# A change to a kernel

A Trainium2 kernel in raw Bass. Each change is traced through the code before it is run; then its result is given, and at the end why.

## The inputs

From the reference program:

~~~python
D_MODEL = 1024
BATCH = 1
SEQ = 2048
DEPTH = 1
D_MIX = D_MODEL
D_POOL = D_MIX // 2
POOL_WINDOWS = (2, 4, 8, 16)
N_POOL_GROUPS = len(POOL_WINDOWS)
POOL_GROUP_DIM = D_POOL // N_POOL_GROUPS
D_ATTN = D_MIX - D_POOL
HEAD_DIM = 64
N_HEADS = D_ATTN // HEAD_DIM
Q_BLOCK = 128
D_FF = ((8 * D_MODEL // 3 + 127) // 128) * 128
CONV_WIDTH = 3
EPS = 1e-6
D_IN_PROJ = D_POOL + 3 * D_ATTN
kernel_name = "hymba_pool_stickbreaking_convffn"
_drawn_inputs = setup_inputs
def setup_inputs(seed: int = 0) -> dict:
    key = jax.random.key(seed)
    ks = jax.random.split(key, 20)
    f32 = jnp.float32
    def nrm(k, shape, scale):
        return jax.random.normal(k, shape, f32) * scale
    def gain(k, n):
        return 1.0 + 0.05 * jax.random.normal(k, (DEPTH, n), f32)
    return {
        "x": jax.random.normal(ks[0], (BATCH, SEQ, D_MODEL), f32),
        "norm_mix_pre": gain(ks[1], D_MODEL),
        "w_in": nrm(ks[2], (DEPTH, D_MODEL, D_IN_PROJ), D_MODEL ** -0.5),
        "w_pool": nrm(ks[3], (DEPTH, N_POOL_GROUPS, POOL_GROUP_DIM, POOL_GROUP_DIM), POOL_GROUP_DIM ** -0.5),
        "pool_scale": gain(ks[4], D_POOL),
        "attn_scale": gain(ks[5], D_ATTN),
        "w_out": nrm(ks[6], (DEPTH, D_MIX, D_MODEL), D_MIX ** -0.5),
        "norm_mix_post": gain(ks[7], D_MODEL),
        "norm_ffn_pre": gain(ks[8], D_MODEL),
        "w_up": nrm(ks[9], (DEPTH, D_MODEL, 2 * D_FF), D_MODEL ** -0.5),
        "conv_w": nrm(ks[10], (DEPTH, CONV_WIDTH, 2 * D_FF), CONV_WIDTH ** -0.5),
        "conv_b": nrm(ks[11], (DEPTH, 2 * D_FF), 0.01),
        "w_down": nrm(ks[12], (DEPTH, D_FF, D_MODEL), D_FF ** -0.5),
        "norm_ffn_post": gain(ks[13], D_MODEL),
    }
def setup_inputs(seed=0):
    import zlib
    import numpy as np
    out = dict(_drawn_inputs(seed))
    spreads = {}
    factors = {'conv_b': 7.054}
    for name, (base, spread) in spreads.items():
        noise = np.random.default_rng([zlib.crc32(name.encode()), seed]).standard_normal(out[name].shape)
        drawn = base * np.exp(spread * noise) if base else spread * noise
        out[name] = __import__('jax').numpy.asarray(drawn.astype(out[name].dtype))
    for name, factor in factors.items():
        out[name] = (out[name] * factor).astype(out[name].dtype)
    return out
~~~

## The kernel

This version passes the check below. Parts that the changes do not touch are left out, as marked.

~~~python
from contextlib import ExitStack
import concourse.bass as bass
from concourse import mybir
F32 = mybir.dt.float32
F32R = mybir.dt.float32r
ALU = mybir.AluOpType
ACT = mybir.ActivationFunctionType
AX = mybir.AxisListType
P = 128
BANK = 512
EPS = 1e-6
MASKED_SCORE = -1e30
POOL_WINDOWS = (2, 4, 8, 16)
HEAD_DIM = 64
# ... lines 15 to 20 left out
def freed(step, ring=LEAD, lead=LEAD):
# ... lines 22 to 24 left out
class Names:
    def __init__(self, nc, stack):
        self.nc, self.stack, self.made = nc, stack, []
    def sb(self, name, shape, dtype=F32, side="left"):
        return self.stack.enter_context(self.nc.sbuf_tensor(name, shape, dtype, side=side))
    def pad(self, side):
        base, top = -(-self.nc.sbuf_base // UNIT) * UNIT, self.nc.sbuf_top // UNIT * UNIT
        room = (ROW_OFFSET - base if side == "left" else top - ROW_OFFSET) % ROW
        if room:
            self.sb(f"pad_{side}{base}", [P, room // 4], side=side)
    def ps(self, name, shape, dtype=F32):
        return self.stack.enter_context(self.nc.psum_tensor(name, shape, dtype))
    def sem(self, name):
        self.made.append(self.stack.enter_context(self.nc.semaphore(name)))
        return self.made[-1]
    def sems(self, name, n):
        return [self.sem(f"{name}{i}") for i in range(n)]
def as_f32(tile):
    return tile.bitcast(F32)
def phase_values(nc, a, c, s, hT, w_first, wv_rest, w_split, v_stored, bridge):
# ... lines 45 to 47 left out
    with ExitStack() as stack:
# ... lines 49 to 51 left out
        gain = n.sb("gain", [P, d])
        wv_hi, wv_lo = n.sb("wv_hi", [P, kc, d_v], F32R), n.sb("wv_lo", [P, kc, d_v], F32R)
        squares = bridge[:, 3, :].bitcast(mybir.dt.bfloat16)
        stat = n.sb("stat", [P, 2, 4])
        rows = n.sb("rows", [P, 6, P])
# ... lines 57 to 76 left out
        with nc.Block() as block:
            @block.sync
            def _(sp):
# ... lines 80 to 85 left out
                def load_wv(i):
                    first, end, place = places[i]
# ... lines 88 to 123 left out
            def _(act):
                def statistics(t):
# ... lines 126 to 131 left out
                    act.activation(stat[:, slot, 1:2], stat[:, slot, 0:1], ACT.Sqrt, scale=1.0 / d,
                                   bias=c["eps"][:, 0:1]).then_inc(root_done, 1)
# ... lines 134 to 142 left out
                def wv_half(k):
                    load, place = wv_of(k)
# ... lines 145 to 202 left out
                        dve.tensor_copy(c["cols"][:, 0:4 * n_conv + 8], cols_ps[:, 0:4 * n_conv + 8])
# ... lines 204 to 246 left out
def head_loads(s, tiles, heads, tiles_of, pair, e):
    q_hi, q_lo, k_both, v_both = tiles_of
    half = slice(e * HEAD_DIM, (e + 1) * HEAD_DIM)
    moves = []
    for part in range(2):
        rows = slice(part * HEAD_DIM, (part + 1) * HEAD_DIM)
        moves.append((as_f32(k_both[rows, :]), s["qk"][pair + heads // 2, part, half, :]))
        for hi_lo, to in enumerate((q_hi, q_lo)):
# ... lines 255 to 260 left out
def phase_projections(nc, a, c, s, hT, w_first, w_split, v_stored, bridge, pooling_rows, first_head, qk_out):
# ... lines 262 to 264 left out
    with ExitStack() as stack:
        n = Names(nc, stack)
        pool_out = n.sb("pool_out", [P, 2, BANK])
        w_hi, w_lo = ([w_split[i], n.sb(f"w_{x}1", [P, kc, P], F32R)] for i, x in enumerate(("hi", "lo")))
        w_f = [w_first, n.sb("w_f1", [P, kc, P])]
        rows = pooling_rows[:, :]
# ... lines 271 to 287 left out
        with nc.Block() as block:
            @block.sync
            def _(sp):
# ... lines 291 to 299 left out
                def store(b):
                    for j in range(groups):
                        sp.wait_ge(qk_read, b * groups + j + 1)
                        sp.dma_start(s["qk"][b, 0, :, j * BANK:(j + 1) * BANK], as_f32(qk_hi[:, j % 2, :])).then_inc(qk_out[j % 2], 16)
                        sp.dma_start(s["qk"][b, 1, :, j * BANK:(j + 1) * BANK], as_f32(qk_lo[:, j % 2, :])).then_inc(qk_out[j % 2], 16)
# ... lines 305 to 333 left out
            def _(act):
# ... lines 335 to 341 left out
                def copy_group(g):
                    for j in range(groups):
                        count = g * groups + j
# ... lines 345 to 348 left out
                def half_qk(i, e):
                    for j in range(groups):
                        count = (i * 2 + e) * groups + j
# ... lines 352 to 367 left out
            def _(dve):
# ... lines 369 to 376 left out
                steps = [0]
# ... lines 378 to 386 left out
                for b, window in enumerate(POOL_WINDOWS):
                    for t in range(pad):
                        last = dve.memset(ramp[:, t:t + 1], 1.0 / min(t + 1, window))
# ... lines 390 to 404 left out
                def split_qk(i, e):
                    for j in range(groups):
                        count = (i * 2 + e) * groups + j
# ... lines 408 to 452 left out
def phase_attention(nc, a, c, s, wide, bridge, retired, first_head, qk_out, mixed_out, mix_start):
# ... lines 454 to 456 left out
    scale = HEAD_DIM ** -0.5
# ... lines 458 to 470 left out
    with ExitStack() as stack:
# ... lines 472 to 500 left out
        def steps(eng, step):
# ... lines 502 to 532 left out
        with nc.Block() as block:
            @block.sync
            def _(sp):
# ... lines 536 to 540 left out
                def store_head(pair, e, first=0, end=tiles):
                    sp.wait_ge(o_read, done((pair * 2 + e) * tiles + (end - 1), lead))
                    row, cols = (pair * 2 + e) * HEAD_DIM, slice(first * P, end * P)
                    sp.dma_start(s["merged"][bass.ds(a["d_pool"] + row, HEAD_DIM), cols], mixed[e][0:HEAD_DIM, cols]).then_inc(mixed_out[e], 16)
                    sp.dma_start(s["attn_low"][bass.ds(row, HEAD_DIM), cols], mixed[e][HEAD_DIM:P, cols]).then_inc(mixed_out[e], 16)
                def load_first_merged(t):
                    cols = slice(t * P, (t + 1) * P)
# ... lines 548 to 608 left out
            def _(pool):
# ... lines 610 to 625 left out
                    pool.tensor_tensor(merged[:, n_pool:, :], merged[:, n_pool:, :], mix_start["low"][t], ALU.add).then_inc(first_whole, 1)
# ... lines 627 to 630 left out
                def step(i, u, behind):
# ... lines 632 to 637 left out
                    if behind(weight_lag):
# ... lines 639 to 645 left out
                        at = col(q, key) + 1
# ... lines 647 to 650 left out
            def _(dve):
# ... lines 652 to 659 left out
                    dve.tensor_tensor(mix_start["lo"], mix_start["merged"][0], as_f32(mix_start["hi"]), ALU.subtract)
# ... lines 661 to 664 left out
                def step(i, u, behind):
# ... lines 666 to 674 left out
                    if u < total:
# ... lines 676 to 688 left out
                        at = col(q, key)
# ... lines 690 to 708 left out
            def _(pe):
# ... lines 710 to 735 left out
                def values(i, u, t):
                    e, q, key, w, first, last = units[u]
# ... lines 738 to 762 left out
def phase_mix(nc, a, c, s, wide, bridge, up_start, mixed_out, mix_start):
# ... lines 764 to 768 left out
    with ExitStack() as stack:
# ... lines 770 to 785 left out
        stat = n.sb("stat_mix", [P, 2, 12])
# ... lines 787 to 802 left out
        def steps(eng, step, after_loop=2):
# ... lines 804 to 816 left out
        with nc.Block() as block:
            @block.sync
            def _(sp):
# ... lines 820 to 829 left out
                def store_x(t, slot, pair):
                    def store(block, operand, sem):
                        sp.dma_start(s["x7"][operand][:, :, bass.ts(pair, P)], x8[:, block, :, :]).then_inc(sem, 16)
# ... lines 833 to 921 left out
            def _(act):
# ... lines 923 to 926 left out
                def root(out, in_, width, sem):
                    act.activation(out, in_, ACT.Sqrt, scale=1.0 / width, bias=c["eps"][:, 0:1]).then_inc(sem, 1)
# ... lines 929 to 985 left out
            def _(dve):
# ... lines 987 to 1003 left out
                def step(t, slot, uses):
# ... lines 1005 to 1007 left out
                    if is_tile(t):
                        dve.wait_ge(roots_done, done(t))
                        dve.reciprocal(stat[:, slot, 2:4], stat[:, slot, 0:2]).then_inc(recips_done, 1)
                    if is_tile(t - 1):
                        dve.wait_ge(mix_root, done(t - 1))
                        dve.reciprocal(stat[:, 1 - slot, 6:7], stat[:, 1 - slot, 5:6]).then_inc(mix_recip, 1)
                        dve.wait_ge(mix_recip, done(t - 1))
                        dve.scalar_tensor_tensor(out=mix[1 - slot][:, :], in0=mix[1 - slot][:, :], scalar=stat[:, 1 - slot, 6:7],
                                                 in1=gains[:, 0, :], op0=ALU.mult, op1=ALU.mult).then_inc(y_done, 1)
                    if isinstance(t, int) and t == tiles:
                        dve.wait_ge(y_done, done(t - 1))
# ... lines 1019 to 1023 left out
                    if is_tile(t - 1):
                        dve.wait_ge(x2_root, done(t - 1))
                        dve.reciprocal(stat[:, 1 - slot, 9:10], stat[:, 1 - slot, 8:9]).then_inc(x2_recip, 1)
                        dve.wait_ge(x2_recip, done(t - 1))
                        dve.wait_ge(turned, freed(t - 1))
                        dve.scalar_tensor_tensor(out=hn[1 - slot][:, :], in0=xt[1 - slot][:, :], scalar=stat[:, 1 - slot, 9:10],
                                                 in1=gains[:, 1, :], op0=ALU.mult, op1=ALU.mult).then_inc(hn_done, 1)
                    if is_tile(t):
                        dve.wait_ge(pool_scaled, done(t))
                        dve.wait_ge(mix_mm_done, done(t))
                        dve.scalar_tensor_tensor(out=mix[slot][:, :], in0=attn_ps[:, :], scalar=stat[:, slot, 3:4], in1=mix[slot][:, :],
                                                 op0=ALU.mult, op1=ALU.add).then_inc(mix_done, 1)
                    if is_tile(t + 2) and not (isinstance(t, int) and t >= tiles - 2):
                        whole(t + 2, slot, uses + 1)
                def right_low(operand, count):
                    dve.wait_ge(start_hi_done, count)
                    dve.tensor_tensor(up_start["x_lo"][operand], as_f32(up_start["x_lo"][operand]), as_f32(up_start["x_hi"][operand]), ALU.subtract)
                def left_low(i, source, count):
                    dve.wait_ge(start_hi_done, count)
# ... lines 1043 to 1048 left out
            def _(pe):
                for sem in (ss_done, pool_mm_done, mix_mm_done, turned):
                    pe.sem_inc(sem, LEAD)
# ... lines 1052 to 1069 left out
                def part_product(part, t, slot):
                    t_hi, t_lo = halves_of(t, slot)
                    bank, sem, free = ((pool_ps, pool_mm_done, pool_scaled), (attn_ps, mix_mm_done, mix_done))[part]
                    pe.wait_ge(free, freed(t, 1))
                    for k in range(n_pool):
                        row = part * n_pool + k
                        for j, (m, w) in enumerate(((t_hi, w_hi), (t_hi, w_lo), (t_lo, w_hi))):
                            for half in range(d // BANK):
                                cols = slice(half * BANK, (half + 1) * BANK)
                                mm = pe.matmul(bank[:, cols], m[:, row, :], w[half][:, row, :],
# ... lines 1080 to 1092 left out
                steps(pe, step)
DOWN_PASSES = (("a11", "b11", False, 0, 8), ("a12", "b21", True, 0, 8), ("s1", "t1", False, 0, 8), ("s4", "b22", True, 0, 8),
               ("s2", "t2", False, 0, 8), ("s3", "t3", True, 0, 8), ("a22", "t4", True, 0, 4), ("a22", "t4", True, 4, 8))
F_OPERANDS = ("a11", "a12", "a22", "s1", "s2", "s3", "s4")
def f_sums(pool, f, f_sum, sem, first):
# ... lines 1098 to 1100 left out
    pool.tensor_tensor(s3, a11, a21, ALU.subtract).then_inc(sem, 1)
    pool.wait_ge(sem, first + 1)
    pool.tensor_tensor(s2, s1, a11, ALU.subtract).then_inc(sem, 1)
    pool.wait_ge(sem, first + 3)
    pool.tensor_tensor(s4, a12, s2, ALU.subtract).then_inc(sem, 1)
F_SUM_ORDER = ((0, "s1"), (2, "s3"), (1, "s2"), (3, "s4"))
def phase_down(nc, a, c, s, out, down, bridge):
    seq, d = a["seq"], a["d"]
# ... lines 1109 to 1117 stand in the diff
        n = Names(nc, stack)
# ... lines 1119 to 1124 stand in the diff
        x2 = [n.sb(f"x2_{i}", [P, d]) for i in range(4)]
# ... lines 1126 to 1135 stand in the diff
        (gain_in, half_done, split_done, t_done, k_done, tile_done, act_evac, dve_evac, sq_done, bias_done,
         root_done, recip_done, gained, y_done) = (n.sem(x) for x in names)
        f_out, s_out, f_sum_done = down["f_out"], down["s_out"], down["f_sum_done"]
        last_tap, last_conv, last_f = (n.sem(x) for x in ("last_tap", "last_conv", "last_f"))
        w_rows = a["w_down"][0].rearrange("(k two p) n -> k two p n", two=2, p=P)
        def token_tile(half, t):
            return (t // 4) * 8 + 4 * half + t % 4
# ... lines 1143 to 1165 stand in the diff
                count_t += DOWN_PASSES[p][1] in made
                sums_made[g] = count_t
            else:
                sums_made[g] = t4_made[k]
            behind = g - t4_lag - first_step[4]
            if 0 <= behind < n_k:
# ... lines 1172 to 1178 stand in the diff
            if k == n_k - 1:
                eng.wait_ge(tile_done, tiles_before[p + 1])
            else:
                eng.wait_ge(k_done, p * (n_k - 1) + k + 1)
        def tile_ended(eng, p, t):
            eng.wait_ge(tile_done, tiles_before[p] + t - DOWN_PASSES[p][3] + 1)
        def moved_by_act(p, t):
            return n_t * p + t + 1
        def moved_by_dve(p, t):
            return n_t * (min(p, 6) - 2) + t + 1
        with nc.Block() as block:
            @block.sync
            def _(sp):
                for sem in y_out:
                    sp.sem_inc(sem, 16)
                def load(g):
                    p, k = steps[g]
                    left, right, _, first, end = DOWN_PASSES[p]
                    slot, rows = g % ring, w_rows[k]
                    place, columns = left_of(g)
                    if g >= ring:
                        product_ended(sp, user_before(g))
                    if p == 1 and k == 0:
                        sp.wait_ge(f_out[1], stored(units // 2, 32))
# ... lines 1203 to 1209 stand in the diff
                        block = {"b11": rows[0, :, 0:BANK], "b21": rows[1, :, 0:BANK], "b22": rows[1, :, BANK:]}[right]
                        sp.dma_start(b_f[slot][:, 0, :], block).then_inc(b_in[slot], 16)
                    elif right == "t1":
                        sp.dma_start(b_f[slot][:, :, :].rearrange("p h n -> p (h n)"), rows[0]).then_inc(b_in[slot], 16)
                    elif right == "t2":
                        sp.dma_start(b_f[slot][:, 0, :], rows[1, :, BANK:]).then_inc(b_in[slot], 16)
                    elif right == "t3":
                        sp.dma_start(b_f[slot][:, 0, :], rows[1, :, BANK:]).then_inc(b_in[slot], 16)
                        sp.dma_start(b_f[slot][:, 1, :], rows[0, :, BANK:]).then_inc(b_in[slot], 16)
                    if p == 4:
                        if k >= len(b4_f):
                            sp.wait_ge(t_done, t4_made[k - len(b4_f)])
                        sp.dma_start(b4_f[k % len(b4_f)], rows[1, :, 0:BANK]).then_inc(b4_in[k % len(b4_f)], 16)
                def load_x2(half, t):
                    place, uses = t % 4, half * (n_t // 4) + t // 4
                    sp.wait_ge(y_out[place], stored(uses))
                    sp.dma_start(x2[place][:, :], s["x2"][token_tile(half, t)]).then_inc(x2_in[place], 16)
                def store(half, t):
                    sp.wait_ge(y_done, half * n_t + t + 1)
                    sp.dma_start(out_tiles[token_tile(half, t)], x2[t % 4][:, :]).then_inc(y_out[t % 4], 16)
                def store_last_f():
                    sp.wait_ge(last_f, 1)
                    for half, operand in enumerate(("a12", "a22")):
                        sp.dma_start(s["f7"][F_OPERANDS.index(operand), n_k - 1][:, BANK:],
                                     down["f"][1][:, half * BANK:(half + 1) * BANK]).then_inc(f_out[1], 16)
                    for k, (i, operand) in enumerate(F_SUM_ORDER):
                        sp.wait_ge(f_sum_done, 4 * (units // 2) + k + 1)
                        sp.dma_start(s["f7"][F_OPERANDS.index(operand), n_k - 1][:, BANK:], down["f_sum"][:, i, :]).then_inc(s_out, 16)
                for g in (1, 2):
                    load(g)
# ... lines 1240 to 1246 stand in the diff
                        load_x2(0, k)
                    if p == 5 and k >= 5:
                        store(0, k - 5)
                    if p == 5 and 6 <= k < 10:
                        load_x2(0, k - 2)
                    if p == 6 and k < 2:
# ... lines 1253 to 1264 stand in the diff
                    sp.wait_ge(sem, stored(2 * n_t // 4))
            @block.gpsimd
            def _(pool):
                pool.wait_ge(last_f, 1)
                f_sums(pool, down["f"], down["f_sum"], f_sum_done, 4 * (units // 2))
                pool.wait_ge(gain_in, 16)
                def weights(g):
                    p, k = steps[g]
                    right, slot = DOWN_PASSES[p][1], g % ring
                    pool.wait_ge(b_in[slot], b_loads[g])
                    if right == "t2":
                        pool.wait_ge(split_done, both_halves(first_step[2] + k))
                    x, y = {"t1": (b_f[slot][:, 1, :], b_f[slot][:, 0, :]), "t3": (b_f[slot][:, 0, :], b_f[slot][:, 1, :])}.get(
                        right, (b_f[slot][:, 0, :], t_sum[:, k, :]))
                    to = b_f[slot][:, 0, :] if right == "t3" else t_sum[:, k, :]
                    pool.tensor_tensor(to, x, y, ALU.subtract).then_inc(t_done, 1)
                def weights_t4(k):
# ... lines 1282 to 1290 stand in the diff
                def gain_first(t):
                    pool.wait_ge(dve_evac, moved_by_dve(6, t))
                    pool.tensor_tensor(c2[:, t, 0:BANK], last[:, t % 4, :], gain[:, 0:BANK], ALU.mult).then_inc(gained, 1)
                for g, (p, k) in enumerate(steps):
                    if DOWN_PASSES[p][1] in made and p < 6:
# ... lines 1296 to 1303 stand in the diff
                for t in range(n_t // 2, n_t):
                    gain_second(t)
                for t in range(n_t):
                    gain_first(t)
            @block.scalar
# ... lines 1309 to 1322 stand in the diff
                    act.activation(to, ps[t][:, :], ACT.Copy).then_inc(act_evac, 1)
                def square(rows, into, count):
                    act.wait_ge(sq_done, count)
                    act.activation(junk[:, 0:rows.shape[-1]], rows, ACT.Square, accum_out=into).then_inc(sq_done, 1)
# ... lines 1327 to 1350 stand in the diff
                    if g:
                        half(g)
# ... lines 1353 to 1358 stand in the diff
                        second_rows_half(k - 1)
                    if p == 7 and 1 <= k < 5:
                        second_rows(k - 1)
                for t in range(4, n_t):
                    second_rows(t)
            @block.vector
# ... lines 1365 to 1376 stand in the diff
                    to, other = {2: (second, first), 3: (c1[:, t, BANK:], first), 4: (c1[:, t, BANK:], c1[:, t, BANK:]),
                                 5: (second, second)}.get(p, (last[:, t % 4, :], first))
                    if p == 2:
                        dve.wait_ge(act_evac, moved_by_act(0, t))
                    elif p == 4:
                        dve.wait_ge(dve_evac, moved_by_dve(3, t))
                    elif p == 5:
# ... lines 1384 to 1397 stand in the diff
                                             op0=ALU.mult, op1=ALU.add).then_inc(y_done, 1)
                def last_value_conv():
                    conv, cols, taps = down["conv"][1], down["cols"], down["taps"]
                    for i, (back, kind) in enumerate(((1, 2), (2, 1))):
                        if i == 0:
                            dve.wait_ge(last_tap, 1)
                        else:
                            dve.wait_ge(last_conv, 1)
                        dve.scalar_tensor_tensor(out=conv, in0=cols[:, 1, 2 - back:2 - back + 2 * BANK], scalar=taps[:, 1, kind, 1, :],
                                                 in1=conv, op0=ALU.mult, op1=ALU.add).then_inc(last_conv, 1)
                def last_f_product():
# ... lines 1409 to 1411 left out
                    dve.tensor_tensor(down["f"][1], down["conv"][0], down["conv"][1], ALU.mult).then_inc(last_f, 1)
                last_value_conv()
                for g, (p, k) in enumerate(steps):
# ... lines 1415 to 1418 left out
                    if k == 0 and 3 <= p <= 5:
                        for t in range(n_t):
                            move(p - 1, t)
                    if k == 0 and p == 6:
                        for t in range(4):
                            move(5, t)
                    if 1 <= k < 5 and p == 6:
                        move(5, k + 3)
                    if k == 0 and p == 7:
                        for t in range(4):
# ... lines 1429 to 1457 stand in the diff
                    for t in range(first, end):
                        if k == 0 and 1 <= p <= 2:
                            pe.wait_ge(act_evac, moved_by_act(p - 1, t))
                        elif k == 0 and p >= 3:
                            pe.wait_ge(dve_evac, moved_by_dve(min(p, 6) - 1, t))
# ... lines 1463 to 1471 stand in the diff
def phase_up(nc, a, c, s, bridge, up_start, down):
    kc, seq = a["kc"], a["seq"]
    half, span = kc // 2, 2 * BANK
    n_ff = a["n_ff2"] // 2
    parts = seq // span
    units = parts * n_ff
    with ExitStack() as stack:
        n = Names(nc, stack)
# ... lines 1480 to 1487 left out
        w_f = [up_start["w_f"], bridge[:, :, :].rearrange("p a (b n) -> p (a b) n", n=P).rearrange("p (h k) n -> p h k n", h=2)]
        rest = [n.sb(f"wu_{x}1", [P, 4, half, P], F32R) for x in ("hi", "lo")]
# ... lines 1490 to 1492 left out
        cols, taps = down["cols"], down["taps"]
# ... lines 1494 to 1499 left out
        gate_even, value_last, gate_odd_ps, value_chain = (
            [n.ps(f"{x}{i}", [P, BANK]) for i in range(2)] for x in ("gate_even_ps", "value_odd_ps", "gate_odd_ps", "value_chain_ps"))
        w_in_, x_in = n.sems("wu_in", 2), n.sems("x7_in", 7)
# ... lines 1503 to 1510 left out
        columns = c["cols"][:, 0:4 * a["n_ff2"]].rearrange("p (k h j) -> p k h j", k=4, h=2)
# ... lines 1512 to 1547 left out
        with nc.Block() as block:
            @block.sync
            def _(sp):
                for sem in f_out + [s_out]:
                    sp.sem_inc(sem, 16)
                sp.sem_inc(w_in_[0], 32)
# ... lines 1554 to 1556 left out
                def load_x(part, operand):
                    sp.dma_start(as_f32(x_lo[operand]), s["x7"][operand][:, :, part * BANK:(part + 1) * BANK]).then_inc(x_in[operand], 16)
                for operand in range(5):
                    sp.sem_inc(x_in[operand], 16)
# ... lines 1561 to 1591 left out
                def place(operand, part, row):
                    return s["f7"][F_OPERANDS.index(operand), row][:, part * BANK:(part + 1) * BANK]
                def store(u, part, j, e, pair):
                    before = part - 1 if isinstance(j, int) and j == 0 else part
                    done_pair = pair - (1 - e)
                    row = done_pair - before * (n_ff // 2)
                    sp.wait_ge(f_done, u + 1)
                    if e:
                        sp.dma_start(place("a11", before, row), f[0][:, 0:BANK]).then_inc(f_out[0], 16)
                        return
                    store_odd(before, row)
                    for k, (i, operand) in enumerate(F_SUM_ORDER):
                        sp.wait_ge(f_sum_done, done_pair * 4 + (k + 5))
                        sp.dma_start(place(operand, before, row), f_sum[:, i, :]).then_inc(s_out, 16)
# ... lines 1606 to 1655 left out
            def _(act):
# ... lines 1657 to 1678 left out
                def unit(u, part, j, e, pair):
                    last, first = is_last(u), is_first(u)
# ... lines 1681 to 1749 left out
            def _(dve):
# ... lines 1751 to 1796 left out
                def unit(u, part, j, e, pair):
                    last, first = is_last(u), is_first(u)
# ... lines 1799 to 1847 left out
                        dve.tensor_tensor(down["lo"][:, 0:a["d"]], as_f32(down["lo"][:, 0:a["d"]]), as_f32(down["hi"][:, 0:a["d"]]), ALU.subtract)
# ... lines 1849 to 1855 left out
                        dve.tensor_tensor(down["lo"][:, a["d"]:], down["b_f"], as_f32(down["hi"][:, a["d"]:]), ALU.subtract)
# ... lines 1857 to 1868 left out
                dve.memset(cols[:, :, 0:2], 0.0).then_inc(carried, 1)
# ... lines 1870 to 1879 left out
            def _(pe):
# ... lines 1881 to 1895 left out
                def unit(u, part, j, e, pair):
                    last, begins = is_last(u), isinstance(u, int) and u < 2
# ... lines 1898 to 1922 left out
def build(nc, a, out):
    d = a["x"].shape[2]
    seq = a["x"].shape[1]
    a.update(d=d, seq=seq, tiles=seq // P, kc=d // P, d_in=a["w_in"].shape[2], d_pool=a["pool_scale"].shape[1],
             d_attn=a["attn_scale"].shape[1], n_ff2=a["conv_b"].shape[1] // P, conv_width=a["conv_w"].shape[1])
# ... lines 1928 to 1940 left out
    with ExitStack() as stack:
        n = Names(nc, stack)
        c = {"cols": n.sb("cols", [P, 4 * a["n_ff2"] + 8]), "ones": n.sb("ones", [P, 2]), "eps": n.sb("eps", [P, 1])}
        n.pad("left")
        c.update(ident=n.sb("ident", [P, P]), ident_r=n.sb("ident_r", [P, P], F32R), not_before=n.sb("not_before", [P, P], F32R))
        bridge = n.sb("bridge", [P, 4, BANK])
        qk_out = n.sems("qk_out", 2)
        pooling = ExitStack()
        with ExitStack() as inner:
            m = Names(nc, inner)
            hT = [m.sb(f"hT{i}", [P, a["kc"], seq], F32R) for i in range(2)]
            w_first = m.sb("w_f0", [P, a["kc"], P])
            v_stored = m.sems("v_stored", 2)
            with ExitStack() as loaded:
                wv_rest = Names(nc, loaded).sb("wv_rest", [P, 4, a["d_attn"]])
            w_split = [m.sb(f"w_{x}0", [P, a["kc"], P], F32R) for x in ("hi", "lo")]
            retired = phase_values(nc, a, c, s, hT, w_first, wv_rest, w_split, v_stored, bridge)
# ... lines 1958 to 1964 stand in the diff
        pooling.close()
        n.pad("right")
        half = a["kc"] // 2
        x8 = n.sb("x8", [P, 8, half, P], side="right")
        wu_halves = [n.sb(f"wu_{x}0", [P, 3, half, P], F32R, side="right") for x in ("hi", "lo")]
        def pair_of(tile, i):
            return tile[:, i:i + 2, :, :].rearrange("p s c n -> p (s c) n")
        mixed_out = n.sems("mixed_out", 2)
        mix_start = {"merged": [pair_of(x8, 0), pair_of(x8, 4)], "squares": pair_of(x8, 2), "low": [x8[:, 6, :, :], x8[:, 7, :, :]],
                     "hi": pair_of(wu_halves[0], 0), "lo": pair_of(wu_halves[1], 0), "merged_in": n.sems("first_merged_in", 2),
                     "whole": n.sem("first_whole"), "squared": n.sem("first_squared"), "scaled": n.sem("first_scaled"),
                     "hi_done": n.sem("first_hi_done")}
        phase_attention(nc, a, c, s, wide, bridge, retired, first_head, qk_out, mixed_out, mix_start)
# ... lines 1978 to 1986 left out
        phase_mix(nc, a, c, s, wide, bridge, up_start, mixed_out, mix_start)
        cols, taps = m.sb("up_cols", [P, 2, 2 + 2 * BANK]), m.sb("taps", [P, 2, 4, 2, 1])
        m.pad("left")
        flat = [up_start[x][:, :, :, :].rearrange("p h c n -> p (h c n)") for x in ("a_hi", "a_lo")]
        down = {"cols": cols, "taps": taps, "conv": [up_start["x8"][:, 2 * i:2 * i + 2, :, :].rearrange("p b c t -> p (b c t)") for i in range(2)],
                "hi": flat[0], "lo": flat[1], "b_f": up_start["w_f"][:, 0, 0:half, :].rearrange("p c n -> p (c n)"), "f_sum": n.sb("f_sum", [P, 4, BANK], side="right"),
                "f": [up_start["x8"][:, 4 + 2 * i:6 + 2 * i, :, :].rearrange("p b c t -> p (b c t)") for i in range(2)],
                "f_out": n.sems("f_out", 2), "s_out": n.sem("f_sums_out"), "f_sum_done": n.sem("f_sum_done")}
# ... lines 1995 to 2011 left out
~~~

## The check

Each version is built for the chip and then run in the instruction-level simulator with its race detector on. The run must end, and the outputs must be finite and agree with the reference within bounds. A version can fail by a data race, a semaphore race, a deadlock, NaN or inf, wrong values, a read of memory that it has not written, or a refusal by the build. The simulator fills memory that was never written with NaN and refuses most reads of bytes that still belong to an earlier tile. The race detector takes semaphore waits and drains, with what follows from them, as order. Queue order serves between TensorE's matmuls and transposes, except in the row-tile case below; on another engine it does not order a compute instruction's write after an earlier compute instruction's read, whatever the distance. It also counts as data races, when nothing orders them, two engines on one PSUM bank and 32-partition quadrant, reads included; two matmuls from different row tiles of one tiling mode into one bank and quadrant; and two Pool instructions in which different Q7 cores both read or both write the same 16 partitions, the cores being counted from each operand's start partition. A wait on an engine's compute instruction covers its earlier compute instructions. Most reads of SBUF or PSUM bytes last written under another tensor's name are refused, padding included.

## Change 1, to the kernel above

~~~diff
--- before.py
+++ after.py
@@ -1109,9 +1109,10 @@
     n_k, n_t = a["n_ff2"] // 4, a["tiles"] // 2
     units = a["n_ff2"]
     steps = [(p, k) for p in range(len(DOWN_PASSES)) for k in range(n_k)]
-    ring, late_ring = 3, 4
+    ring, late_ring = 3, 9
     first_step = {p: p * n_k for p in range(len(DOWN_PASSES))}
     first_late = first_step[6]
+    by_tile = len(steps) - 6
     made = ("t1", "t2", "t3", "t4")
     t4_lag = 2
     with ExitStack() as stack:
@@ -1119,6 +1120,8 @@
         hi = [down["hi"]] + [n.sb(f"down_hi{i}", [P, d + BANK], F32R)[:, :] for i in range(1, ring)]
         lo = [down["lo"]] + [n.sb(f"down_lo{i}", [P, d + BANK], F32R)[:, :] for i in range(1, ring)]
         b_f = [n.sb(f"down_b{i}", [P, 2, BANK]) for i in range(ring)]
+        with ExitStack() as ended:
+            t_lo, t_hi = (Names(nc, ended).sb(f"down_t_{x}", [P, n_k, BANK], F32R) for x in ("lo", "hi"))
         t_sum = n.sb("down_t", [P, n_k, BANK])
         c1, c2 = n.sb("down_c1", [P, n_t, d]), n.sb("down_c2", [P, n_t, d])
         last = n.sb("down_last", [P, 4, BANK])
@@ -1126,10 +1129,10 @@
         gain = n.sb("gain_down", [P, d])
         junk = n.sb("junk_down", [P, d], mybir.dt.bfloat16)
         stat = n.sb("stat_down", [P, 2 * n_t, 4])
-        bias = n.sb("bias_down", [P, n_t, 2])
+        bias = n.sb("bias_down", [P, 2, n_t, 2])
         ps = [n.ps(f"down_ps{i}", [P, BANK]) for i in range(n_t)]
         b4_f = [bridge[:, i, :] for i in range(4)]
-        a_in, b_in, b4_in = n.sems("down_a_in", late_ring), n.sems("down_b_in", ring), n.sems("down_b4_in", len(b4_f))
+        a_in, b_in, b4_in = n.sems("down_a_in", ring + late_ring), n.sems("down_b_in", ring), n.sems("down_b4_in", len(b4_f))
         x2_in, y_out = n.sems("x2_in", 4), n.sems("y_out", 4)
         names = ("gain_down_in", "half_done", "split_done", "t_done", "k_done", "tile_done", "act_evac", "dve_evac", "sq_down", "bias_down",
                  "root_down", "recip_down", "gained", "y_done")
@@ -1143,23 +1146,29 @@
         out_tiles = out[0].rearrange("(t p) d -> t p d", p=P)
         def slot_of(g):
             return g % ring if g < first_late else (g - first_late) % late_ring
+        def left_sem(g):
+            return slot_of(g) + (ring if g >= first_late else 0)
         def left_of(g):
             if g < first_late:
                 return slot_of(g), slice(0, d)
-            return (0, slice(0, BANK)) if slot_of(g) == ring else (slot_of(g), slice(d - BANK, d))
-        def right_of(g):
-            return (1, slice(0, BANK)) if slot_of(g) == ring else (slot_of(g), slice(d, d + BANK))
+            place, third = divmod(slot_of(g), ring)
+            return place, slice(third * BANK, (third + 1) * BANK)
+        def right_halves(g):
+            p, k = steps[g]
+            if p >= 6:
+                return t_hi[:, k, :], t_lo[:, k, :]
+            return hi[slot_of(g)][:, d:], lo[slot_of(g)][:, d:]
         def user_before(g):
             late = g - first_late
-            return g - ring if late < ring else first_late - ring + 1 if late == ring else g - late_ring
+            return g - ring if late < 0 else first_late - ring + late // ring if late < late_ring else g - late_ring
         def weights_of(g):
             p, k = steps[g]
             return t_sum[:, k, :] if DOWN_PASSES[p][1] in ("t1", "t2", "t4") else b_f[g % ring][:, 0, :]
         a_loads, b_loads, sums_made, t4_made = {}, {}, {}, {}
-        slots_a, slots_b, count_t = [0] * late_ring, [0] * ring, 0
+        slots_a, slots_b, count_t = [0] * (ring + late_ring), [0] * ring, 0
         for g, (p, k) in enumerate(steps):
-            slots_a[slot_of(g)] += 16 if g else 0
-            a_loads[g] = slots_a[slot_of(g)]
+            slots_a[left_sem(g)] += 16 if g else 0
+            a_loads[g] = slots_a[left_sem(g)]
             if p < 6:
                 slots_b[g % ring] += (0 if g == 0 else 32 if DOWN_PASSES[p][1] == "t3" else 16)
                 b_loads[g] = slots_b[g % ring]
@@ -1172,7 +1181,7 @@
                 count_t += 1
                 t4_made[behind] = count_t
         def both_halves(g):
-            return 2 * g
+            return 2 * g if steps[g][0] < 7 else 2 * (first_step[7] - 1) + g - first_step[7] + 1
         tiles_before = {p: sum(end - first for _, _, _, first, end in DOWN_PASSES[:p]) for p in range(len(DOWN_PASSES) + 1)}
         def product_ended(eng, g):
             p, k = steps[g]
@@ -1203,7 +1212,7 @@
                     if p == 2 and k == 0:
                         sp.wait_ge(s_out, stored(units // 2, 64))
                     source = s["f7"][F_OPERANDS.index(left), k]
-                    sp.dma_start(as_f32(lo[place][:, columns]), source[:, first * P:end * P]).then_inc(a_in[slot_of(g)], 16)
+                    sp.dma_start(as_f32(lo[place][:, columns]), source[:, first * P:end * P]).then_inc(a_in[left_sem(g)], 16)
                     if p >= 6:
                         return
                     if right in ("b11", "b21", "b22"):
@@ -1240,7 +1249,11 @@
                 sp.dma_start(gain[:, :], a["norm_ffn_post"][0].partition_broadcast(P)).then_inc(gain_in, 16)
                 for g in range(3, len(steps)):
                     p, k = steps[g]
-                    load(g)
+                    late = g - first_late
+                    for ahead in ((g,) if late < 0 else range(first_late + ring * late, first_late + ring * (late + 1)) if late < ring
+                                  else (g + late_ring - ring,)):
+                        if ahead < len(steps):
+                            load(ahead)
                     if g == 5:
                         store_last_f()
                     if p == 4 and k < 4:
@@ -1253,12 +1266,9 @@
                         store(0, 6 + k)
                     if p == 6 and 2 <= k < 6:
                         load_x2(1, k - 2)
-                    if p == 7 and k >= 7:
-                        store(1, k - 7)
-                    if p == 7 and k >= 9:
-                        load_x2(1, k - 5)
-                for t in range(6, n_t):
-                    load_x2(1, t)
+                for t in range(4):
+                    store(1, t)
+                    load_x2(1, 4 + t)
                 for t in range(4):
                     store(1, 4 + t)
                 for sem in y_out:
@@ -1282,9 +1292,10 @@
                     pool.wait_ge(b4_in[k % len(b4_f)], 16 * (k // len(b4_f)) + 16)
                     pool.wait_ge(split_done, both_halves(first_step[4] + k))
                     pool.tensor_tensor(t_sum[:, k, :], b4_f[k % len(b4_f)], t_sum[:, k, :], ALU.subtract).then_inc(t_done, 1)
-                def gain_whole(t):
-                    pool.wait_ge(sq_done, n_t + t + 1)
-                    pool.tensor_tensor(c1[:, t, :], c1[:, t, :], gain[:, :], ALU.mult).then_inc(gained, 1)
+                def gain_rows(half, t):
+                    pool.wait_ge(sq_done, half * n_t + t + 1)
+                    cols = slice(half * BANK, (half + 1) * BANK)
+                    pool.tensor_tensor(c1[:, t, cols], c1[:, t, cols], gain[:, cols], ALU.mult).then_inc(gained, 1)
                 def gain_second(t):
                     pool.wait_ge(sq_done, 2 * n_t + t + 1)
                     pool.tensor_tensor(c2[:, t, BANK:], c2[:, t, BANK:], gain[:, BANK:], ALU.mult).then_inc(gained, 1)
@@ -1296,8 +1307,10 @@
                         weights(g)
                     if 0 <= g - t4_lag - first_step[4] < n_k:
                         weights_t4(g - t4_lag - first_step[4])
+                    if p == 2 and 3 <= k < 3 + n_t:
+                        gain_rows(0, k - 3)
                     if p == 5 and 2 <= k < 2 + n_t:
-                        gain_whole(k - 2)
+                        gain_rows(1, k - 2)
                     if p == 6 and 2 <= k < 2 + n_t // 2:
                         gain_second(k - 2)
                 pool.wait_ge(dve_evac, moved_by_dve(6, 0))
@@ -1309,14 +1322,18 @@
             def _(act):
                 def half(g):
                     p, k = steps[g]
-                    (left, columns), (right, w_columns) = left_of(g), right_of(g)
-                    act.wait_ge(a_in[slot_of(g)], a_loads[g])
+                    left, columns = left_of(g)
+                    act.wait_ge(a_in[left_sem(g)], a_loads[g])
                     act.activation(hi[left][:, columns], as_f32(lo[left][:, columns]), ACT.Copy).then_inc(half_done, 1)
+                    if p == 7:
+                        return
                     if DOWN_PASSES[p][1] in made:
                         act.wait_ge(t_done, sums_made[g])
                     else:
                         act.wait_ge(b_in[g % ring], b_loads[g])
-                    act.activation(hi[right][:, w_columns], weights_of(g), ACT.Copy).then_inc(half_done, 1)
+                    if p == 6:
+                        act.wait_ge(y_done, k // 2 + 1)
+                    act.activation(right_halves(g)[0], weights_of(g), ACT.Copy).then_inc(half_done, 1)
                 def keep(p, t):
                     tile_ended(act, p, t)
                     to = c2[:, t, 0:BANK] if p == 0 else c1[:, t, 0:BANK]
@@ -1327,24 +1344,31 @@
                     act.wait_ge(sq_done, count + 1)
                 def root(into, summed, offset):
                     act.activation(into, summed, ACT.Sqrt, scale=1.0 / d, bias=offset).then_inc(root_done, 1)
+                def rows_half(half, rows, t):
+                    into = bias[:, half, t, :]
+                    square(rows, into[:, 0:1], 2 * half * n_t + t)
+                    act.activation(into[:, 1:2], into[:, 0:1], ACT.Identity, scale=1.0 / d, bias=c["eps"][:, 0:1]).then_inc(bias_done, 1)
+                def rows_whole(half, rows, t):
+                    count = half * n_t + t
+                    act.wait_ge(bias_done, count + 1)
+                    square(rows, stat[:, count, 0:1], (2 * half + 1) * n_t + t)
+                    root(stat[:, count, 1:2], stat[:, count, 0:1], bias[:, half, t, 1:2])
+                def first_rows_half(t):
+                    act.wait_ge(act_evac, moved_by_act(1, t))
+                    rows_half(0, c1[:, t, 0:BANK], t)
                 def first_rows(t):
                     act.wait_ge(dve_evac, moved_by_dve(4, t))
-                    square(c1[:, t, :], stat[:, t, 0:1], n_t + t)
-                    root(stat[:, t, 1:2], stat[:, t, 0:1], c["eps"][:, 0:1])
+                    rows_whole(0, c1[:, t, BANK:], t)
                 def second_rows_half(t):
                     act.wait_ge(dve_evac, moved_by_dve(5, t))
-                    square(c2[:, t, BANK:], bias[:, t, 0:1], 2 * n_t + t)
-                    act.activation(bias[:, t, 1:2], bias[:, t, 0:1], ACT.Identity, scale=1.0 / d, bias=c["eps"][:, 0:1]).then_inc(bias_done, 1)
+                    rows_half(1, c2[:, t, BANK:], t)
                 def second_rows(t):
                     act.wait_ge(dve_evac, moved_by_dve(6, t))
-                    act.wait_ge(bias_done, t + 1)
-                    square(last[:, t % 4, :], stat[:, n_t + t, 0:1], 3 * n_t + t)
-                    root(stat[:, n_t + t, 1:2], stat[:, n_t + t, 0:1], bias[:, t, 1:2])
+                    rows_whole(1, last[:, t % 4, :], t)
                 def last_value_tap():
                     act.activation(down["conv"][1], down["cols"][:, 1, 2:], ACT.Identity, scale=down["taps"][:, 1, 3, 1, :],
                                    bias=down["taps"][:, 1, 0, 1, :]).then_inc(last_tap, 1)
                 last_value_tap()
-                act.sem_inc(sq_done, n_t)
                 for g, (p, k) in enumerate(steps):
                     if p == 1 and k == 0:
                         act.wait_ge(last_f, 1)
@@ -1353,6 +1377,8 @@
                     if p >= 1 and k == 0 and p <= 2:
                         for t in range(n_t):
                             keep(p - 1, t)
+                    if p == 2 and 1 <= k < 1 + n_t:
+                        first_rows_half(k - 1)
                     if p == 5 and 1 <= k < 1 + n_t:
                         first_rows(k - 1)
                     if p == 6 and 1 <= k < 1 + n_t:
@@ -1365,12 +1391,15 @@
             def _(dve):
                 def split(g):
                     p, k = steps[g]
-                    (left, columns), (right, w_columns) = left_of(g), right_of(g)
-                    dve.wait_ge(half_done, both_halves(g) - 1)
+                    left, columns = left_of(g)
+                    dve.wait_ge(half_done, both_halves(g) - (p < 7))
                     dve.tensor_tensor(lo[left][:, columns], as_f32(lo[left][:, columns]), as_f32(hi[left][:, columns]),
                                       ALU.subtract).then_inc(split_done, 1)
+                    if p == 7:
+                        return
+                    high, low = right_halves(g)
                     dve.wait_ge(half_done, both_halves(g))
-                    dve.tensor_tensor(lo[right][:, w_columns], weights_of(g), as_f32(hi[right][:, w_columns]), ALU.subtract).then_inc(split_done, 1)
+                    dve.tensor_tensor(low, weights_of(g), as_f32(high), ALU.subtract).then_inc(split_done, 1)
                 def move(p, t):
                     tile_ended(dve, p, t)
                     first, second = c2[:, t, 0:BANK], c2[:, t, BANK:]
@@ -1384,14 +1413,14 @@
                         dve.wait_ge(dve_evac, moved_by_dve(2, t))
                     elif p == 7:
                         dve.wait_ge(sq_done, 3 * n_t + t - 4 + 1)
-                        dve.wait_ge(gained, 2 * n_t + t - 4 + 1)
+                        dve.wait_ge(gained, 3 * n_t + t - 4 + 1)
                     dve.tensor_tensor(to, ps[t][:, :], other, ALU.add).then_inc(dve_evac, 1)
                 def rows_done(half, t):
                     count = half * n_t + t
                     dve.wait_ge(root_done, count + 1)
                     dve.reciprocal(stat[:, count, 2:3], stat[:, count, 1:2]).then_inc(recip_done, 1)
                     dve.wait_ge(recip_done, count + 1)
-                    dve.wait_ge(gained, (2 * n_t if half else 0) + t + 1)
+                    dve.wait_ge(gained, (3 if half else 1) * n_t + t + 1)
                     dve.wait_ge(x2_in[t % 4], 16 * (half * (n_t // 4) + t // 4) + 16)
                     rows = (c1, c2)[half][:, t, :]
                     dve.scalar_tensor_tensor(out=x2[t % 4][:, :], in0=rows, scalar=stat[:, count, 2:3], in1=x2[t % 4][:, :],
@@ -1429,29 +1458,26 @@
                             move(6, t)
                     if p == 5 and k >= 3:
                         rows_done(0, k - 3)
-                    if p == 7 and 4 <= k < 8:
-                        rows_done(1, k - 4)
-                move(7, 4)
-                move(7, 5)
-                rows_done(1, 4)
-                move(7, 6)
-                move(7, 7)
-                for t in range(5, n_t):
+                for t in range(4):
+                    rows_done(1, t)
+                for t in range(4, n_t):
+                    move(7, t)
                     rows_done(1, t)
             @block.tensor
             def _(pe):
                 def products(g, t):
                     p, k = steps[g]
                     first, adds = DOWN_PASSES[p][3], DOWN_PASSES[p][2]
-                    (left, columns), (right, w_columns) = left_of(g), right_of(g)
+                    left, columns = left_of(g)
+                    high, low = right_halves(g)
                     at = columns.start + (t - first) * P
-                    for j, (x, w) in enumerate(((hi, hi), (hi, lo), (lo, hi))):
-                        m = pe.matmul(ps[t][:, :], x[left][:, at:at + P], w[right][:, w_columns], start=(not adds and k == 0 and j == 0),
+                    for j, (x, w) in enumerate(((hi, high), (hi, low), (lo, high))):
+                        m = pe.matmul(ps[t][:, :], x[left][:, at:at + P], w, start=(not adds and k == 0 and j == 0),
                                       stop=(k == n_k - 1 and j == 2), skip_group_check=adds)
                     if k == n_k - 1:
                         m.then_inc(tile_done, 1)
                     return m
-                for g, (p, k) in enumerate(steps[:-2]):
+                for g, (p, k) in enumerate(steps[:by_tile]):
                     first, end = DOWN_PASSES[p][3:5]
                     if g:
                         pe.wait_ge(split_done, both_halves(g))
@@ -1463,9 +1489,10 @@
                         m = products(g, t)
                     if k < n_k - 1:
                         m.then_inc(k_done, 1)
-                pe.wait_ge(split_done, both_halves(len(steps) - 1))
                 for t in range(*DOWN_PASSES[-1][3:5]):
-                    for g in (len(steps) - 2, len(steps) - 1):
+                    for g in range(by_tile, len(steps)):
+                        if t == DOWN_PASSES[-1][3]:
+                            pe.wait_ge(split_done, both_halves(g))
                         products(g, t)
 UP_ORDER = ("s1t1", "a12b21", "s2t2", "s4b22", "s3t3", "next a11b11", "a22t4")
 UP_LEFT = ("a11", "s1", "a12", "s2", "s4", "s3", "a22")
@@ -1958,7 +1985,7 @@
             with ExitStack() as rows:
                 pooling_rows = Names(nc, rows).sb("pooling_rows", [P, 4 * seq + PAD_COLUMNS], side="right")
             first_head = Names(nc, pooling).sb("first_head", [P, 4 * seq + PAD_COLUMNS], F32R, side="right")
-            retired += phase_projections(nc, a, c, s, hT, w_first, w_split, v_stored, bridge, pooling_rows, first_head, qk_out)
+            retired += phase_projections(nc, a, c, s, hT, w_first, w_split, v_stored, bridge, pooling_rows, first_head, qk_out) + m.made
         upper = ExitStack()
         m = Names(nc, upper)
         wide = [m.sb(f"wide{i}", [P, a["kc"], BANK], F32R) for i in range(4)]
~~~

### Trace

1. The hunks, in order.
- `late_ring` 4→9, and new `by_tile`.
- `t_lo`, `t_hi` [P,11,512] F32R are made in a stack that closes before `t_sum`.
- `bias` becomes [P,2,8,2]. `a_in` grows to 12 semaphores.
- New `left_sem`, `left_of`, `right_halves`, `user_before`, and `both_halves` for pass 7.
- SP: the late loads are issued ahead, and the last stores and x2 loads are reordered.
- Pool: `gain_whole` becomes `gain_rows` in two halves.
- ACT: no weights in pass 7, a `y_done` wait in pass 6, squares of c1 in halves, `sem_inc(sq_done, n_t)` gone.
- DVE: `split`, the `gained` counts, the tail.
- PE: the last six steps go tile by tile.
- `m.made` joins `retired`.

2. Constants. D_FF = 2816, so `n_ff2` = 44, `n_k` = 11, `n_t` = 8 and there are 88 steps. `first_late` = 66, pass 7 starts at 77, `by_tile` = 82.

3. Is each late load issued once? g=66 loads 66..68, g=67 loads 69..71, g=68 loads 72..74. From g=69 on it is g+6, so g=81 loads 87 and g=82 would load 88, which `if ahead < len(steps)` drops. Every step from 66 to 87 is loaded once.

4. Is the room free? Late 0..8 take place `slot // 3`, thirds of 512 columns of a 1536-column tile. `user_before` gives 63, 64, 65, whose places are 0, 1, 2. The last third was step 63's right operand in place 0, freed by the same product. Late 9 (g=75) waits for 66. g=85 waits for 76 (k=10), that is `tile_done` >= `tiles_before[7]` = 52. g=86 and 87 wait for 77 and 78, `k_done` 71 and 72. PE raises `k_done` in `steps[:by_tile]`, which covers 77..81, so both values are reached.

5. `a_in`: late steps use semaphores 3..11, starting from zero. Slot 0 has g=66, 75, 84, giving 16, 32, 48. Each next load waits for the product of the one before, which followed ACT's wait, so two DMAs never share a count in flight.

6. Split counts. Steps 1..76 give two each, 152. g=77 gives 152+1 = 153, g=87 gives 163. In pass 7 ACT and DVE return after one increment, and `both_halves(g) - (p < 7)` subtracts nothing there. In pass 6 the left split waits 2g-1 and the right 2g. The counts match.

7. The overlap. `t_lo` takes 11*512*4 = 22528 bytes at the base, `t_hi` the next 22528. `t_sum` (22528) then lands exactly on `t_lo`, and `c1` (32768) starts where `t_hi` does. Can a read see another name's bytes? In pass 6 ACT reads `t_sum[:, k, :]`, then DVE reads it and writes `t_lo[:, k, :]` at the same addresses, element for element. Pass 7 reads only `t_hi` and `t_lo`, through `right_halves`. Nothing reads `t_sum[k]` afterwards, since its Pool updates ended with t4 and `t_done` precedes ACT's copy.

8. Does `t_hi[k]` overwrite a live c1? It covers bytes 2048k..2048k+2048, inside tile k//2 of 4096 bytes. ACT waits `y_done >= k // 2 + 1`: k=0 wants 1, k=5 wants 3, k=10 wants 6. `rows_done(0, t)` raises y_done to t+1 and is c1[t]'s last reader, after waiting for the squares (`root_done`) and Pool's gains (`gained`). The access is ordered. No cycle arises, for DVE reaches `rows_done(0, 5)` in pass 5 at k=8 without needing pass 6.

9. Is c1's first half final at pass 2? `keep(1, t)` writes `c1[:, t, 0:BANK]`, and the printed `move` destinations are c2's second half, c1's second half and `last`. So it is final. `first_rows_half` waits `moved_by_act(1, t)` = 9+t, which the keeps of pass 2, k=0 supply before k=1.

10. `sq_done` without the initial 8: counts are t, 8+t, 16+t, 24+t, executed in passes 2, 5, 6, and 7 with its tail. `square` waits count and count+1, which also orders `junk` and the sum read next. `bias_done` runs 1..8, then 9..16; `rows_whole` waits `half * n_t + t + 1`. The root adds the second half's sum to (first sum)/d + eps, which is the same mean.

11. `gained`: `gain_rows(0)` gives 1..8, `gain_rows(1)` 9..16, `gain_second` 17..24, `gain_first` 25..32. `rows_done` waits 8+t+1 and 24+t+1, matching. `move(7, t)` waits 24+t-4+1 and the square count 24+t-4+1, so `last[t % 4]` has been read by Pool and ACT. Pool at pass 2, k=3 waits for ACT's k=1 square, which does not depend on a later Pool step. The last one, `gain_rows(0, 7)` at k=10, needs k=8.

12. The tail. DVE does `rows_done(1, 0..3)` once `gain_first(0..3)` is done; those need only the pass 6 tiles moved at pass 7, k=0. SP then does `store(1, 0)` and `load_x2(1, 4)`. DVE's `rows_done(1, 4)` needs that load and its own `move(7, 4)`, just issued. `load_x2(1, 4)` waits `stored(3)`, whose third store has been issued. No cycle appears.

13. PE tail: for t=4 it waits `split_done` at each g of 82..87, and the other tiles reuse those halves. The load of 87 waits only for step 78, done in the main loop. `start` is false throughout pass 7, so the order by tile changes no `has_written` clear. DVE reads bank t after `tile_done` for t, while PE is in later banks.

14. Operands: the matmuls take F32R slices written by ACT and DVE, [P,512] with fp32 output in one bank. Pool touches SBUF only.

15. Space: `bias` adds 64 bytes, and the closed stack peaks at 45056, below what `t_sum`, `c1` and `c2` take afterwards. The total cannot be formed from the printed lines.

16. Semaphores: eight more in `phase_down`. `m.made` holds the two `v_stored`, which go to the projections and, through `retired`, to the attention phase. The lines that use `retired` and the projections' waits are left out, so their clear or reuse stays unresolved. Nothing printed uses `v_stored` after the projections.

17. The riskiest new access is ACT writing `t_hi[:, k, :]` over c1, closed by `act.wait_ge(y_done, k // 2 + 1)`. A residual risk lies in the unseen semaphore accounting. The printed lines point to a pass.

Verdict before the run: it passes the check (chance of passing: 83 in 100).

### Result

The version passed the check.

## Why change 1 passed

A near version failed with a semaphore race:

~~~text
SemaphoreRace: SP (I-16567) increments semaphore 128:down_a_in1 from 352 to 368 and is not ordered after Activation (I-17210)'s wait for it >= 352, which can be met by SP (I-16551) (incremented it to 352) and also by this update: on hardware the wait may pass after either.
~~~

From that version to this one (the hunks that bear on the fault; one other is left out):

~~~diff
--- before.py
+++ after.py
@@ -1133,5 +1133,5 @@
         ps = [n.ps(f"down_ps{i}", [P, BANK]) for i in range(n_t)]
         b4_f = [bridge[:, i, :] for i in range(4)]
-        a_in, b_in, b4_in = n.sems("down_a_in", late_ring), n.sems("down_b_in", ring), n.sems("down_b4_in", len(b4_f))
+        a_in, b_in, b4_in = n.sems("down_a_in", ring + late_ring), n.sems("down_b_in", ring), n.sems("down_b4_in", len(b4_f))
         x2_in, y_out = n.sems("x2_in", 4), n.sems("y_out", 4)
         names = ("gain_down_in", "half_done", "split_done", "t_done", "k_done", "tile_done", "act_evac", "dve_evac", "sq_down", "bias_down",
@@ -1147,4 +1147,6 @@
         def slot_of(g):
             return g % ring if g < first_late else (g - first_late) % late_ring
+        def left_sem(g):
+            return slot_of(g) + (ring if g >= first_late else 0)
         def left_of(g):
             if g < first_late:
@@ -1164,8 +1166,8 @@
             return t_sum[:, k, :] if DOWN_PASSES[p][1] in ("t1", "t2", "t4") else b_f[g % ring][:, 0, :]
         a_loads, b_loads, sums_made, t4_made = {}, {}, {}, {}
-        slots_a, slots_b, count_t = [0] * late_ring, [0] * ring, 0
+        slots_a, slots_b, count_t = [0] * (ring + late_ring), [0] * ring, 0
         for g, (p, k) in enumerate(steps):
-            slots_a[slot_of(g)] += 16 if g else 0
-            a_loads[g] = slots_a[slot_of(g)]
+            slots_a[left_sem(g)] += 16 if g else 0
+            a_loads[g] = slots_a[left_sem(g)]
             if p < 6:
                 slots_b[g % ring] += (0 if g == 0 else 32 if DOWN_PASSES[p][1] == "t3" else 16)
@@ -1211,5 +1213,5 @@
                         sp.wait_ge(s_out, stored(units // 2, 64))
                     source = s["f7"][F_OPERANDS.index(left), k]
-                    sp.dma_start(as_f32(lo[place][:, columns]), source[:, first * P:end * P]).then_inc(a_in[slot_of(g)], 16)
+                    sp.dma_start(as_f32(lo[place][:, columns]), source[:, first * P:end * P]).then_inc(a_in[left_sem(g)], 16)
                     if p >= 6:
                         return
@@ -1322,5 +1324,5 @@
                     p, k = steps[g]
                     left, columns = left_of(g)
-                    act.wait_ge(a_in[slot_of(g)], a_loads[g])
+                    act.wait_ge(a_in[left_sem(g)], a_loads[g])
                     act.activation(hi[left][:, columns], as_f32(lo[left][:, columns]), ACT.Copy).then_inc(half_done, 1)
                     if p == 7:
~~~

The easiest place to break was the left loads issued ahead. `user_before(67)` gives late = 1 and `first_late - ring + late // ring` = 63, so the load of step 67 waits only for the product of step 63. Step 64 may still be unread by ACT.

The near version counted both with `a_in[slot_of(g)]`, and both steps have slot 1. Steps 1, 4, ..., 64 are 22 loads, so `a_loads[64]` = 22 * 16 = 352, and step 67 raises `down_a_in1` to 368. That is the pair in the message: ACT's wait for 352, and an increment from 352 to 368 not ordered after it. The step numbers are derived from the counts.

`left_sem` adds `ring` for late steps, so step 67 counts on `a_in[4]`, from zero. Within one late semaphore a load waits for the product of g - 9, which follows ACT's wait for that load. Early loads wait for the product of g - 3. The kernel before change 1 shared slots 0 to 2 too, but there `late < ring` gave `g - ring`, so step 67 waited for step 64.

The rule comes from the message: a wait must not be one that can be met by one increment and also by another that is not ordered after it. The Trainium skill's DMA page gives the chip hazard: two DMAs in flight on one semaphore can fill a count before the first has landed.

The trace in hindsight. The forecast was right. Step 5 decided it: late steps on `a_in` 3..11, with 16, 32, 48 for steps 66, 75 and 84, each load after the previous product. Recounted, these hold. Step 4 had the gate that makes separation necessary (63, 64, 65), but the trace did not draw out the clash with the waits of steps 64 and 65, and named `t_hi` over `c1` as the riskiest access instead. That access is closed by `y_done` as step 8 says. Step 16 rested on left-out lines and step 15 could not form the space total; the pass settles both for the build and simulator. Step 12 used `stored`, whose definition is not printed.

To carry over. When a change lets DMA loads run further ahead under an earlier gate, check for each semaphore that the gate of the next increment follows the consumer's wait for the previous one. A free destination does not prove that its semaphore is free.
